# A change to a kernel

A Trainium2 kernel in Tile. Each change is traced through the code before it is run; then its result is given, and at the end why.

## The inputs

From the reference program:

~~~python
D_MODEL = 1024
BATCH = 1
SEQ = 256
DEPTH = 2
MLA_HEADS = 4
MLA_NOPE = 128
MLA_ROPE = 64
MLA_V = 128
MLA_Q_RANK = 384
MLA_KV_RANK = 256
ROPE_THETA = 10000.0
DIFF_HEADS = 4
DIFF_QK = 64
DIFF_V = 2 * DIFF_QK
MIX_WIDTH = MLA_HEADS * MLA_V + DIFF_HEADS * DIFF_V
IN_SIZES = (MLA_Q_RANK, MLA_KV_RANK, MLA_ROPE,
            DIFF_HEADS * 2 * DIFF_QK, DIFF_HEADS * 2 * DIFF_QK, DIFF_HEADS * DIFF_V)
IN_COLS = MLA_Q_RANK + MLA_KV_RANK + MLA_ROPE + 3 * DIFF_HEADS * 2 * DIFF_QK
NUM_BUCKETS = 32
MAX_DISTANCE = 128
D_FF_DENSE = 2816
N_EXPERTS = 8
TOP_K = 2
D_FF_EXPERT = 3584
N_DENSE = (DEPTH + 1) // 2
N_MOE = DEPTH // 2
DN_ALPHA = (2 * DEPTH) ** 0.25
DN_BETA = (8 * DEPTH) ** -0.25
BLOCK_Q = 128
PLE_DIM = 256
N_EVEN = (DEPTH + 1) // 2
N_ODD = DEPTH // 2
RG_WIDTH = 512
RG_BLOCKS = 8
RG_BLOCK = RG_WIDTH // RG_BLOCKS
RG_CONV = 4
RG_C = 8.0
ML_HEADS = 4
ML_HEAD_DIM = 128
ML_WIDTH = ML_HEADS * ML_HEAD_DIM
ML_CONV = 4
ML_CHUNK = 64
AT_HEADS = 16
def setup_inputs(seed=0):
    out = dict(first_inputs(seed))
    for name, value in second_inputs(seed + 1).items():
        if name != "x":
            out[name + "_2"] = value
    return out
def setup_inputs(seed=0):
    import zlib
    import numpy as np
    out = dict(_drawn_inputs(seed))
    spreads = {}
    factors = {'mla_q_norm': 8.0,
     'mla_kv_norm': 8.0,
     'diff_lambda': 2.745,
     'diff_norm': 6.262,
     'norm_ple_2': 5.795,
     'rg_b_a_2': 8.0,
     'rg_b_x_2': 8.0,
     'ml_conv_b_2': 7.6,
     'at_q_norm_2': 8.0,
     'at_k_norm_2': 8.0,
     'at_sinks_2': 52.279,
     'ff_conv_b_2': 4.494}
    for name, (base, spread) in spreads.items():
        noise = np.random.default_rng([zlib.crc32(name.encode()), seed]).standard_normal(out[name].shape)
        drawn = base * np.exp(spread * noise) if base else spread * noise
        out[name] = __import__('jax').numpy.asarray(drawn.astype(out[name].dtype))
    for name, factor in factors.items():
        out[name] = (out[name] * factor).astype(out[name].dtype)
    return out
~~~

## The kernel

This version passes the check below. Parts that the changes do not touch are left out, as marked.

~~~python
import heapq
import math
from contextlib import ExitStack
import concourse.bass as bass
import concourse.tile as tile
from concourse import mybir
from concourse._compat import with_exitstack
F32 = mybir.dt.float32
F32R = mybir.dt.float32r
I32 = mybir.dt.int32
AF = mybir.ActivationFunctionType
ALU = mybir.AluOpType
AX = mybir.AxisListType
ADD, SUB, MUL, MAX = ALU.add, ALU.subtract, ALU.mult, ALU.max
P = 128
D = 1024
KD = D // P
S = 256
NT = S // P
DN_ALPHA = 4.0 ** 0.25
LAMBDA_INIT = [0.8 - 0.6 * math.exp(-0.3 * l) for l in range(2)]
C_COLS = 704
CW = 352
FF_DENSE = 2816
FF_EXP = 3584
N_EXP = 8
NEG = -1e30
MAGIC = 0x5F3759DF
RAW_BUFS, W_BUFS, S_BUFS, X_BUFS, ROW_BUFS, SM_BUFS = 5, 4, 40, 8, 2, 20
EXP_FLOATS = 3 * D * FF_EXP
CST = {}
def _cst_layout():
    at = 0
    for name, n in (("ident", 128), ("mask", 256), ("band", 256), ("uincl", 128), ("ustrict", 128),
                    ("sstrict", 128), ("ones", 128), ("iota", 256), ("ropetm", 128), ("tri", 128),
                    ("invf", 32)):
        CST[name] = (at, at + n)
        at += n
    return at
CST_COLS = _cst_layout()
PP = {}
def _pp_layout():
    at = 0
    for name, n in (("dnorm", 2), ("hy_b", 16), ("rg_w", 16), ("rg_b", 4), ("rg_ba", 4), ("rg_bx", 4),
                    ("rg_lam", 4), ("ml_w", 32), ("ml_b", 8), ("ml_n", 4), ("ff_w", 144), ("ff_b", 48)):
        PP[name] = (at, at + n)
        at += n
    return at
PP_COLS = _pp_layout()
ROWS = ["ln1_g0", "ln1_b0", "ln2_g0", "ln2_b0", "ln1_g1", "ln1_b1", "ln2_g1", "ln2_b1",
        "mix0", "ffn0", "ple0", "mix1", "ffn1", "ple1", "c0", "c1", "hyvo", "misc"]
class Ops:
    def __init__(self, nc, tc, sb, psum, wpack, rows):
        self.nc, self.tc, self.sb, self.psum = nc, tc, sb, psum
        self.wpack, self.rows = wpack, rows
        self.at = 0
        self.ahead, self.parts, self.ready = [], [], []
        self.clock, self.seq, self.pending = 0, 0, []
    def later(self, n, fn, *args):
        self.seq += 1
        heapq.heappush(self.pending, (self.clock + n, self.seq, fn, args))
    def tick(self):
        self.clock += 1
        while self.pending and self.pending[0][0] <= self.clock:
            _, _, fn, args = heapq.heappop(self.pending)
            fn(*args)
    def drain(self):
        while self.pending:
            self.clock = max(self.clock, self.pending[0][0])
            _, _, fn, args = heapq.heappop(self.pending)
            fn(*args)
    def prefetch(self, n, F):
        self.ahead = [self.raw(F) for _ in range(n)]
    def raw(self, F):
        if self.ahead:
            t = self.ahead.pop(0)
            assert t.shape[-1] == F
            return t
        t = self.sb.tile([P, 2048], F32, tag="raw", name="raw", bufs=RAW_BUFS)
        self.nc.sync.dma_start(t[:, :F], self.wpack[self.at:self.at + P * F].rearrange("(p f) -> p f", p=P))
        self.at += P * F
        return t[:, :F]
    def split(self, src, hi, lo):
        self.nc.scalar.copy(hi, src)
        self.nc.vector.tensor_tensor(lo, src, hi.bitcast(F32), op=SUB)
    def wsplit(self, src):
        n = src.shape[-1]
        hi = self.sb.tile([P, 1024], F32R, tag="wh", name="wh", bufs=W_BUFS)
        lo = self.sb.tile([P, 1024], F32R, tag="wl", name="wl", bufs=W_BUFS)
        self.split(src, hi[:, :n], lo[:, :n])
        return hi[:, :n], lo[:, :n]
    def _split_next(self, F, n):
        if not self.parts:
            raw = self.raw(F)
            self.parts = [raw[:, c:min(F, c + n)] for c in range(0, F, n)]
        return self.wsplit(self.parts.pop(0))
    def half(self, F, n=1024):
        return self.ready.pop(0) if self.ready else self._split_next(F, n)
    def presplit(self, count, F, n=1024):
        for _ in range(count):
            self.ready.append(self._split_next(F, n))
    def mm3(self, out, lh, ll, rh, rl, start, stop):
        self.nc.tensor.matmul(out, ll, rh, start=start, stop=False)
        self.nc.tensor.matmul(out, lh, rl, start=False, stop=False)
        self.nc.tensor.matmul(out, lh, rh, start=False, stop=stop)
    def ps(self, name="ps"):
        return self.psum.tile([P, 512], F32, tag="ps", name=name, bufs=8)
    def slot(self, dt=F32, name="s"):
        return self.sb.tile([P, 512], dt, tag="s", name=name, bufs=S_BUFS)
    def xtile(self, dt=F32, name="x"):
        return self.sb.tile([P, D], dt, tag="x", name=name, bufs=X_BUFS)
    def row(self, name, n=D):
        t = self.sb.tile([P, D], F32, tag="row", name="row_" + name, bufs=ROW_BUFS)
        i = ROWS.index(name)
        src = self.rows[i:i + 1, :n]
        self.nc.gpsimd.dma_start(t[:, :n], bass.AP(tensor=src.tensor, offset=src.offset, ap=[[0, P], [1, n]]))
        return t[:, :n]
    def small(self, n, name="sm", dt=F32):
        return self.sb.tile([P, 32], dt, tag="sm", name=name, bufs=SM_BUFS)[:, :n]
    def rsqrt(self, v, m, eps, scale=1.0, final=1.0):
        nc = self.nc
        c = (256.0 / 3.0) / final
        w = self.small(m, "rs_w")
        nc.vector.tensor_scalar(w, v, -scale * c * c, -eps * c * c, op0=MUL, op1=ADD)
        y = self.small(m, "rs_y")
        nc.vector.tensor_scalar(y.bitcast(I32), w.bitcast(I32), -0.5, float(MAGIC - 2 ** 30), op0=MUL, op1=ADD)
        z = self.small(m, "rs_z")
        def residual():
            if m == 1:
                nc.vector.scalar_tensor_tensor(z, y, w, y, op0=MUL, op1=MUL)
            else:
                nc.vector.tensor_tensor(z, y, y, op=MUL)
                nc.vector.tensor_tensor(z, z, w, op=MUL)
        residual()
        nc.vector.scalar_tensor_tensor(y, z, 3.0, y, op0=ADD, op1=MUL)
        residual()
        nc.vector.scalar_tensor_tensor(z, z, 40.0 / 3.0, z, op0=ADD, op1=MUL)
        nc.vector.scalar_tensor_tensor(y, z, 80.0, y, op0=ADD, op1=MUL)
        return y
    def new_xT(self, name):
        return XT([self.slot(F32R, f"{name}{i}").rearrange("p (k s) -> p k s", k=2) for i in range(8)])
    def to_xT(self, y, t, X, ident):
        nc = self.nc
        c = slice(t * P, (t + 1) * P)
        for g in range(2):
            pt = self.ps("ptr")
            for k in range(4):
                nc.tensor.transpose(pt[:, k * P:(k + 1) * P], y[:, (4 * g + k) * P:(4 * g + k + 1) * P], ident)
            for h in range(2):
                p3 = pt[:, h * S:(h + 1) * S].rearrange("p (k q) -> p k q", k=2)
                self.split(p3, X.hi[2 * g + h][:, :, c], X.lo[2 * g + h][:, :, c])
    def gemm(self, lhs, parts, nt, head=0, mid=None, skew=0):
        seq = []
        for banks, ks, first, last, w, done in parts:
            kh = 1024 // w
            for i in range(0, len(ks), 2 * kh):
                grp = ks[i:i + 2 * kh]
                for j in range(0, len(grp), kh):
                    kk = grp[j:j + kh]
                    seq.append((banks, kk, w, len(grp) * w, kh * w, first, last, done if kk[-1] == ks[-1] else None))
        held = []
        N = len(seq)
        def emit(items, ts):
            for t in ts:
                for (banks, kk, w, _, _, first, last, _), hi, lo in items:
                    for j, k in enumerate(kk):
                        lh, ll = lhs(k, t)
                        self.mm3(banks[t][:, :w], lh, ll, hi[:, j * w:(j + 1) * w], lo[:, j * w:(j + 1) * w],
                                 k == first, k == last)
# ... lines 170 to 187 left out
    def banks(self, nt=NT):
        return [self.ps("pg") for _ in range(nt)]
    def gemm_cm(self, hi, lo, K, X, out):
        for k in range(K):
            self.mm3(out, hi[:, k * P:(k + 1) * P], lo[:, k * P:(k + 1) * P], X.Hk(k), X.Lk(k), k == 0, k == K - 1)
class XT:
    def __init__(self, tiles):
        self.hi, self.lo = tiles[:4], tiles[4:]
    def Hk(self, k):
        return self.hi[k // 2][:, k % 2, :]
    def Lk(self, k):
        return self.lo[k // 2][:, k % 2, :]
    def __call__(self, k, t):
        c = slice(t * P, (t + 1) * P)
        return self.Hk(k)[:, c], self.Lk(k)[:, c]
class Pairs(XT):
    def __init__(self, hi, lo):
        self.hi, self.lo = ([s.rearrange("p (k s) -> p k s", k=2) for s in v] for v in (hi, lo))
@with_exitstack
def net_kernel(ctx, tc, a, out, taps=None, upto=99):
    nc = tc.nc
    v, act, pe = nc.vector, nc.scalar, nc.tensor
    sb = ctx.enter_context(tc.tile_pool(name="sb", bufs=1))
    psum = ctx.enter_context(tc.tile_pool(name="psum", bufs=1, space=bass.MemoryType.PSUM))
    dram = ctx.enter_context(tc.tile_pool(name="dram", bufs=1, space=bass.MemoryType.DRAM))
    o = Ops(nc, tc, sb, psum, a["wpack"], a["rows"])
    ALLK = list(range(KD))
# ... lines 215 to 219 left out
    def tap(name, ap):
        if taps and name in taps:
            nc.gpsimd.dma_start(taps[name], ap)
    X0 = o.new_xT("x0T")
    for g in range(2):
        xin = sb.tile([P, 4, S], F32, tag="raw", name="xin", bufs=RAW_BUFS)
# ... lines 226 to 228 left out
    cst = sb.tile([P, CST_COLS], F32, tag="cst", name="cst")
    act.dma_start(cst, a["cst"])
    pp = sb.tile([P, PP_COLS], F32, tag="pp", name="pp")
    act.dma_start(pp, a["pp"])
    C = {k: cst[:, u:w] for k, (u, w) in CST.items()}
    Q = {k: pp[:, u:w] for k, (u, w) in PP.items()}
    ident = C["ident"]
    x0 = [o.xtile(name=f"x_{t}") for t in range(NT)]
    bias = sb.tile([P, 4, S], F32, tag="bias", name="bias")
    def bias_rows():
        for t in range(NT):
            nc.gpsimd.dma_start(x0[t], a["x"][tsl(t), :])
        oneh = o.slot(name="oneh")
        nc.gpsimd.dma_start(oneh[:33, :384], a["oneh"])
        relb = o.small(4, "relb")
        v.memset(relb[32:33, :], NEG)
        nc.gpsimd.dma_start(relb[:32, :], a["relb"])
        pb = o.ps("pbias")
        pe.matmul(pb[:4, :384], relb[:33, :], oneh[:33, :384], start=True, stop=True)
        brow = o.slot(name="brow")
        v.tensor_copy(brow[:4, :384], pb[:4, :384])
        bdram = dram.tile([4, 384], F32, tag="bd", name="bdram")
        nc.gpsimd.dma_start(bdram, brow[:4, :384])
        flip = o.slot(name="flip")
        nc.gpsimd.dma_start(flip[:, :P], a["flip"])
        bf = [o.slot(name="bf") for _ in range(2)]
        for g in range(2):
            nc.gpsimd.dma_start(pair(bf[g]), bass.AP(tensor=bdram.tensor, offset=bdram.offset + 768 * g,
                                                     ap=[[1, P], [384, 2], [1, S]]))
        def finish():
            for g in range(2):
                pb = o.ps("pbias")
                pe.matmul(pb, flip[:, :P], bf[g], start=True, stop=True)
                v.tensor_copy(bias[:, 2 * g:2 * g + 2, :], pair(pb))
        o.later(8, finish)
    class LayerNorm:
        def __init__(self, x, gname, bname):
            self.x, self.out, self.st = x, [None] * NT, [None] * NT
            self.G, self.B = o.row(gname), o.row(bname)
        def acc(self, t, n, bank):
            if self.out[t] is None:
                self.out[t], self.st[t] = o.xtile(name="r"), o.small(12, "bn")
            r = self.out[t][:, nsl(n)]
            v.scalar_tensor_tensor(r, self.x[t][:, nsl(n)], DN_ALPHA, bank, op0=MUL, op1=ADD)
            self.stat(t, n)
        def stat(self, t, n):
            v.bn_stats(self.st[t][:, n * 6:(n + 1) * 6], self.out[t][:, nsl(n)])
        def fin(self, t):
            r = self.out[t]
            mv = o.small(2, "mv")
            v.bn_aggr(mv, self.st[t])
            rstd = o.rsqrt(mv[:, 1:2], 1, 1e-5)
            for n in range(2):
                c = nsl(n)
                v.scalar_tensor_tensor(r[:, c], r[:, c], mv[:, 0:1], self.G[:, c], op0=SUB, op1=MUL)
                v.scalar_tensor_tensor(r[:, c], r[:, c], rstd, self.B[:, c], op0=MUL, op1=ADD)
            return r
    class RmsNorm:
        def __init__(self, x, gname, comb=None):
            self.x, self.out, self.ss, self.y = x, [None] * NT, [None] * NT, [None] * NT
            self.G = o.row(gname)
            self.comb = comb or (lambda dst, t, n, bank: v.tensor_tensor(dst, x[t][:, nsl(n)], bank, op=ADD))
        def acc(self, t, n, bank):
            if self.out[t] is None:
                self.out[t] = o.xtile(name="xn")
            self.comb(self.out[t][:, nsl(n)], t, n, bank)
            self.stat(t, n)
        def stat(self, t, n):
            if self.ss[t] is None:
                self.ss[t], self.y[t] = o.small(3, "rss"), o.xtile(name="rmy")
            act.activation(self.y[t][:, nsl(n)], self.out[t][:, nsl(n)], AF.Square, scale=1.0 / 32,
                           accum_out=self.ss[t][:, n:n + 1])
        def fin(self, t):
            y, ss = self.y[t], self.ss[t]
            v.tensor_tensor(ss[:, 2:3], ss[:, 0:1], ss[:, 1:2], op=ADD)
            rstd = o.rsqrt(ss[:, 2:3], 1, 1e-6)
            for n in range(2):
                c = nsl(n)
                v.scalar_tensor_tensor(y[:, c], self.out[t][:, c], rstd, self.G[:, c], op0=MUL, op1=MUL)
            return y
    def boundary(norm, accs, nxt):
        X = o.new_xT("nT")
        accs(0)
        y0 = norm.fin(0)
        if nxt:
            o.presplit(2, *nxt)
        o.to_xT(y0, 0, X, ident)
        accs(1)
        y1 = norm.fin(1)
        return X, lambda: o.to_xT(y1, 1, X, ident)
    def proj(lhs, K, norm, nxt, mid=None):
        b = [o.banks(), o.banks()]
        ks = list(range(K))
        def first():
            for t in range(NT):
                o.later(2, norm.acc, t, 0, b[0][t])
        o.gemm(lhs, [(b[0], ks, 0, K - 1, 512, first), (b[1], ks, 0, K - 1, 512, None)], NT,
               head=4 if mid else 0, mid=mid, skew=4)
        o.drain()
        return boundary(norm, lambda t: norm.acc(t, 1, b[1][t]), nxt)
    def proj_late(lhs, early, late, norm, nxt):
        b = [o.banks(), o.banks()]
        o.gemm(lhs, [(b[0], early, early[0], -1, 512, None), (b[1], early, early[0], -1, 512, None)], NT)
        o.drain()
        o.gemm(lhs, [(b[0], late, -1, late[-1], 512, None), (b[1], late, -1, late[-1], 512, None)], NT, skew=4)
        def accs(t):
            for n in range(2):
                norm.acc(t, n, b[n][t])
        return boundary(norm, accs, nxt)
    def softmax_exp(e, mx, den, bias_col):
        act.activation(e, e, AF.Exp, bias=bias_col, accum_out=den)
    def mixer1(l, X, mid):
        mg = o.new_xT("mgT")
        Gc = o.row(f"c{l}", 640)
        lamr = o.row("misc")
        ls = o.small(8, "lam")
        dng = o.small(1, "dng")
        def lam_chain():
            lt = o.slot(name="lamt")
            for j in range(2):
                u = l * S + 2 * j * 64
                v.tensor_tensor(lt[:, j * 64:(j + 1) * 64], lamr[:, u:u + 64], lamr[:, u + 64:u + 128], op=MUL)
                v.tensor_reduce(ls[:, j:j + 1], lt[:, j * 64:(j + 1) * 64], axis=AX.X, op=ADD)
            act.activation(ls[:, 2:4], ls[:, 0:2], AF.Exp)
            v.tensor_tensor(ls[:, 4:5], ls[:, 3:4], ls[:, 2:3], op=SUB)
            v.tensor_scalar(ls[:, 5:6], ls[:, 4:5], LAMBDA_INIT[l], None, op0=SUB)
            v.tensor_scalar(dng, Q["dnorm"][:, l:l + 1], 1.0 - LAMBDA_INIT[l], None, op0=MUL)
        neglam = ls[:, 5:6]
        cs = [o.xtile(name=f"c{t}") for t in range(NT)]
        ss = o.small(4, "css")
        for n in range(2):
            bc = o.banks()
            o.gemm(X, [(bc, ALLK, 0, KD - 1, CW, None)], NT, head=4 if n == 0 and mid else 0, mid=mid)
            def copy_c(n=n, bc=bc):
                for t in range(NT):
                    if n == 0:
                        act.copy(cs[t][:, :CW], bc[t][:, :CW])
                    else:
                        v.tensor_copy(cs[t][:, CW:C_COLS], bc[t][:, :CW])
            o.later(2, copy_c)
# ... lines 369 to 371 left out
        CQ, CKV = Pairs(*cq), Pairs(*ckv)
# ... lines 373 to 397 left out
        def c_transpose(t):
            c, cols = cs[t], tsl(t)
            pa, pb = o.ps("pca"), o.ps("pcb")
            for k in range(3):
                pe.transpose(pa[:, k * P:(k + 1) * P], c[:, k * P:(k + 1) * P], ident)
            pe.transpose(pa[:, 384:512], krs[t][:, 0:128], ident)
            for k in range(2):
                pe.transpose(pb[:, k * P:(k + 1) * P], c[:, 384 + k * P:384 + (k + 1) * P], ident)
            def evac():
                o.split(pair(pa[:, :S]), CQ.hi[0][:, :, cols], CQ.lo[0][:, :, cols])
                o.split(pa[:, S:384], CQ.hi[1][:, 0, cols], CQ.lo[1][:, 0, cols])
                o.split(pair(pb[:, :S]), CKV.hi[0][:, :, cols], CKV.lo[0][:, :, cols])
                v.tensor_copy(krz[0:64, 0, cols], pa[0:64, 384:512])
                v.tensor_copy(krz[64:128, 1, cols], pa[64:128, 384:512])
# ... lines 412 to 418 left out
        def put_dqk(ch, pc):
            if ch < 4:
                act.copy(dq[ch // 2][:, hsl(ch % 2)], pc)
            else:
                z = pair(kz[ch - 4])
                act.copy(z[0:64, 0, :], pc[0:64, :])
                v.tensor_copy(z[64:128, 1, :], pc[64:128, :])
# ... lines 426 to 434 left out
        def diff_logits(h, t):
            L = P * (t + 1)
            pl = o.ps("pdl")
            pl3 = pair(pl[:, :2 * L])
            z = pair(kz[h])
            pe.matmul(pl3, dq[h // 2][:, (h % 2) * S + t * P:(h % 2) * S + (t + 1) * P], z[:, :, :L], start=True, stop=True)
            e = pair(o.slot(name="de")[:, :2 * L])
            mx = o.small(8, "dmx")
# ... lines 443 to 449 left out
        def diff_mix(h, t, e, mx):
            v.reciprocal(mx[:, 6:8], mx[:, 4:6])
            v.tensor_tensor(mx[:, 7:8], mx[:, 7:8], neglam, op=MUL)
            v.tensor_scalar(e[:, 1, :], e[:, 1, :], mx[:, 7:8], None, op0=MUL)
            v.scalar_tensor_tensor(e[:, 0, :], e[:, 0, :], mx[:, 6:7], e[:, 1, :], op0=MUL, op1=ADD)
            o.later(1, diff_transpose, h, t, e)
        def diff_transpose(h, t, e):
            L = P * (t + 1)
            pt = o.ps("pdt")
            for b in range(t + 1):
                pe.transpose(pt[:, tsl(b)], e[:, 0, tsl(b)], ident)
            aT = o.slot(name="daT")[:, :L]
            act.copy(aT, pt[:, :L])
            o.later(1, diff_pv, h, t, aT)
        def diff_pv(h, t, aT):
            if pos[t] is None:
                pos[t] = o.ps("pdo")
            for b in range(t + 1):
                pe.matmul(pos[t][:, tsl(h)], aT[:, tsl(b)], dv[b][:, tsl(h)], start=b == 0, stop=b == t)
            done[t] += 1
            if done[t] == 4:
                o.later(1, diff_norm, t)
        def diff_norm(t):
            po = pos[t]
            sq = o.slot(name="dsq")
            s4 = o.small(4, "ds4")
            for h in range(4):
                act.activation(sq[:, tsl(h)], po[:, tsl(h)], AF.Square, scale=P ** -0.5, accum_out=s4[:, h:h + 1])
            r4 = o.rsqrt(s4, 4, 1e-5)
            v.tensor_tensor(heads(sq, 4), heads(po, 4), r4[:, :, None].to_broadcast([P, 4, P]), op=MUL)
            o.later(1, diff_outT, t, sq)
        def diff_outT(t, sq):
            pt = o.ps("pdT")
            for h in range(4):
                pe.transpose(pt[:, tsl(h)], sq[:, tsl(h)], ident)
            for g in range(2):
                p3 = pair(pt[:, hsl(g)])
                hi, lo = mg.hi[2 + g][:, :, tsl(t)], mg.lo[2 + g][:, :, tsl(t)]
                act.activation(hi, p3, AF.Copy, scale=dng)
                v.scalar_tensor_tensor(lo, p3, dng, hi.bitcast(F32), op0=MUL, op1=SUB)
# ... lines 490 to 496 left out
        def put_dv():
            for t in range(NT):
                act.copy(dv[t], bv[t])
# ... lines 500 to 507 left out
        def put_qr():
            tq = o.slot(name="tq")
            b2 = [P, 2, S]
            v.tensor_tensor(pair(qr), pair(pqr[0]), cosT[:, 0:1, :].to_broadcast(b2), op=MUL)
            v.tensor_tensor(pair(tq), pair(pqr[1]), cosT[:, 1:2, :].to_broadcast(b2), op=MUL)
            v.tensor_tensor(qr, qr, tq, op=ADD)
        for g in range(4):
# ... lines 515 to 519 left out
            if g < 2:
                pqr.append(pq)
                if g == 1:
                    o.later(1, put_qr)
            else:
                o.later(1, lambda g=g, pq=pq: act.copy(qn[g - 2], pq))
            o.tick()
# ... lines 527 to 540 left out
        def put_vm():
            for t in range(NT):
                act.copy(vm[t], bv2[t])
# ... lines 544 to 548 left out
        def mla_logits(h, t, pT):
            L = P * (t + 1)
            u = (h % 2) * S
            pl = o.ps("pml")[:, :L]
            pe.matmul(pl, qn[h // 2][:, u + t * P:u + (t + 1) * P], kn[h // 2][:, u:u + L], start=True, stop=False)
            pe.matmul(pl, qr[:, (h // 2) * S + t * P:(h // 2) * S + (t + 1) * P], krz[:, h % 2, :L], start=False, stop=True)
            e = o.slot(name="me")[:, :L]
            mx = o.small(4, "mmx")
# ... lines 557 to 561 left out
        def mla_norm(h, t, e, mx, pT):
            v.reciprocal(mx[:, 3:4], mx[:, 2:3])
            v.tensor_scalar(e, e, mx[:, 3:4], None, op0=MUL)
            o.later(0.5, mla_transpose, h, t, e, pT)
        def mla_transpose(h, t, e, pT):
            L = P * (t + 1)
            pt = o.ps("pmt")
            for b in range(t + 1):
                pe.transpose(pt[:, tsl(b)], e[:, tsl(b)], ident)
            act.copy(pT[:, 0:128] if t == 0 else pT[:, 128:384], pt[:, :L])
            o.later(0.5, mla_pv, h, t, pT)
        def mla_pv(h, t, pT):
            g, j = divmod(h, 2)
            if pmo[g] is None:
                pmo[g] = o.ps("pmo")
            for b in range(t + 1):
                src = pT[:, 0:128] if t == 0 else pT[:, 128 + b * P:128 + (b + 1) * P]
                pe.matmul(pmo[g][:, j * S + t * P:j * S + (t + 1) * P], vm[b][:, tsl(h)], src, start=b == 0, stop=b == t)
            mdone[g] += 1
            if mdone[g] == 4:
                o.later(0.5, lambda: o.split(pair(pmo[g]), mg.hi[g], mg.lo[g]))
# ... lines 583 to 591 left out
    def ffn_up(lhs, F, nt, mid=None):
        hT = {}
        def unit(ci, w, pg, pu):
            sg = [None] * nt
            pt = [None] * nt
            def silu():
                for t in range(nt):
                    sg[t] = o.slot(name="sg")
                    act.activation(sg[t][:, :w], pg[t][:, :w], AF.Silu)
            def mul():
                for t in range(nt):
                    v.tensor_tensor(sg[t][:, :w], sg[t][:, :w], pu[t][:, :w], op=MUL)
            def transpose():
                for t in range(nt):
                    pt[t] = o.ps("pht")
                    for b in range(w // P):
                        pe.transpose(pt[t][:, tsl(b)], sg[t][:, tsl(b)], ident)
            def evac():
                for t in range(nt):
                    hi, lo = o.slot(F32R, "hh"), o.slot(F32R, "hl")
                    o.split(pt[t][:, :w], hi[:, :w], lo[:, :w])
                    hT[ci, t] = hi, lo
            return silu, mul, transpose, evac
        for ci, c0 in enumerate(range(0, F, 512)):
# ... lines 616 to 618 left out
            first = ci == 0 and mid
            o.gemm(lhs, [(pg, ALLK, 0, KD - 1, w, None)], nt, head=4 if first else 0, mid=mid if first else None)
            o.later(2, silu)
            o.gemm(lhs, [(pu, ALLK, 0, KD - 1, w, None)], nt)
# ... lines 623 to 625 left out
        def get(k, t):
            hi, lo = hT[k // 4, t]
            return hi[:, tsl(k % 4)], lo[:, tsl(k % 4)]
        return get
    def moe(x, X):
# ... lines 631 to 668 left out
        pp_ = o.ps("ppos")
        nc.tensor.matmul(pp_[:, 0:8], C["ustrict"], sel[:, 0:8], start=True, stop=True)
        nc.tensor.matmul(pp_[:, 8:16], C["ones"], sel[:, 0:8], start=True, stop=False)
        nc.tensor.matmul(pp_[:, 8:16], C["ustrict"], sel[:, 8:16], start=False, stop=True)
        nc.tensor.matmul(pp_[:, 16:24], C["ones"], sel[:, 0:8], start=True, stop=False)
        nc.tensor.matmul(pp_[:, 16:24], C["ones"], sel[:, 8:16], start=False, stop=True)
        cnt = o.small(2, "cnt")
        v.tensor_reduce(cnt[:, 0:1], pp_[:, 16:24], axis=AX.X, op=MAX)
# ... lines 677 to 687 left out
        def rest(e, at):
            dd, xg, sg, hs, y, dt = z2[0], z2[1:3], z2[3], z2[4:11], z2[11:13], z2[13]
            def weights():
                nonlocal at
                for c in range(2):
                    w = w2[wn[0] % 3]
                    wn[0] += 1
                    src = a["wpack"][at:at + P * 2048].rearrange("(p f) -> p f", p=P)
                    nc.sync.dma_start(w, src[:, c * D:(c + 1) * D])
                    yield w
                at += P * 2048
# ... lines 699 to 707 left out
            for ch in range(FF_EXP // 512):
# ... lines 709 to 718 left out
                for b in range(4):
                    nc.tensor.transpose(p2[2][:, b * P:(b + 1) * P], sg[:, b * P:(b + 1) * P], ident)
                v.tensor_copy(hs[ch], p2[2])
            K = FF_EXP // P
# ... lines 723 to 731 left out
            for t in range(NT):
                nc.tensor.transpose(p2[2][:, t * P:(t + 1) * P], dd[:, t * P:(t + 1) * P], ident)
            v.tensor_copy(dt[:, :S], p2[2][:, :S])
            for t in range(NT):
                for n in range(2):
                    c = slice(n * 512, (n + 1) * 512)
                    nc.tensor.matmul(p2[3], dt[:, t * P:(t + 1) * P], y[n], start=True, stop=True)
                    v.scalar_tensor_tensor(r[t][:, c], p2[3], gate[:, t * 8 + e:t * 8 + e + 1], r[t][:, c], op0=MUL, op1=ADD)
        at0 = o.at
        o.prefetch(RAW_BUFS - 2, 2048)
        most = nc.values_load(cnti[0:1, 0:1], min_val=0, max_val=S)
        tc.no_sync_barrier()
        with tc.If(most > P):
            for e in range(N_EXP):
                rest(e, at0 + e * EXP_FLOATS)
# ... lines 747 to 751 left out
        def dispatch(pr, at):
            dd, dt = o.slot(F32R, "dd"), o.slot(F32R, "dt")
            Xp = o.new_xT("xp")
            def onehot():
                for t in range(NT):
                    for j in range(2):
                        e = 2 * pr + j
                        v.tensor_scalar(dd[:, t * S + j * P:t * S + (j + 1) * P], C["iota"][:, :P],
                                        pos[:, t * 8 + e:t * 8 + e + 1], None, op0=ALU.is_equal)
            def gather(k2, src, dst, eng):
                pg = o.ps("pgat")
                for j in range(2):
                    k = 2 * k2 + j
                    for t in range(NT):
                        pe.matmul(pg[:, hsl(j)], src[t][:, tsl(k)], dd[:, hsl(t)], start=t == 0, stop=t == NT - 1)
                o.later(1, act.copy if eng == 0 else v.tensor_copy, dst[k2], pair(pg))
            def back():
                pt = o.ps("pdt")
                for j in range(2):
                    for t in range(NT):
                        pe.transpose(pt[:, j * S + t * P:j * S + (t + 1) * P],
                                     dd[:, t * S + j * P:t * S + (j + 1) * P].bitcast(F32), ident)
                o.later(1, act.copy, dt, pt)
            o.later(at, onehot)
# ... lines 776 to 780 left out
        def combine(e, dt, py):
# ... lines 782 to 786 left out
            def back(t, n):
                pc = o.ps("pcomb")
                lt = dt[:, j * S + t * P:j * S + (t + 1) * P]
                pe.matmul(pc, lt, yl[n], start=True, stop=False)
                pe.matmul(pc, lt, yh[n], start=False, stop=True)
                o.later(1, lambda: v.scalar_tensor_tensor(r[t][:, nsl(n)], pc, gate[:, t * 8 + e:t * 8 + e + 1],
                                                          r[t][:, nsl(n)], op0=MUL, op1=ADD))
            for t in range(NT):
                for n in range(2):
                    o.later(2, back, t, n)
        nxt = dispatch(0, 0)
        o.drain()
        K = FF_EXP // P
        for e in range(N_EXP):
            if e % 2 == 0:
                Xp, dt = nxt
            hT = ffn_up(lambda k, t: Xp(k, e % 2), FF_EXP, 1)
            if e % 2 and e + 1 < N_EXP:
# ... lines 805 to 829 left out
    def hy_mixer(X, mid):
# ... lines 831 to 841 left out
        def put_v():
            for t in range(NT):
                v.tensor_tensor(vv[t], bv[t], vo[:, :512], op=ADD)
# ... lines 845 to 876 left out
        def ml_rows(h):
            pR = o.ps("pR")
            bc = [P, P]
            for i, (ts, cum, mat) in enumerate(((0, nlogf, "uincl"), (0, logf, "sstrict"), (1, nlogf, "uincl"))):
                pe.matmul(pR[:, tsl(i)], z[:, ts * 8 + h:ts * 8 + h + 1].to_broadcast(bc), ident, start=True, stop=False)
                pe.matmul(pR[:, tsl(i)], cum[:, ts * 4 + h:ts * 4 + h + 1].to_broadcast(bc), C[mat], start=False, stop=True)
            o.later(1, ml_weights, h, pR)
        def ml_weights(h, pR):
            for t in range(NT):
                L = P * (t + 1)
                w = o.slot(name="mlw")[:, :L]
                i = t * 4 + h
                v.tensor_tensor(w, pR[:, P * t:P * t + L], C["mask"][:, S - L:S], op=ADD)
                v.tensor_reduce(mt[:, i:i + 1], w, axis=AX.X, op=MAX)
                v.tensor_scalar(nm[:, i:i + 1], mt[:, i:i + 1], -1.0, None, op0=MUL)
                act.activation(w, w, AF.Exp, bias=nm[:, i:i + 1])
                Ws[h, t] = w
        def ml_floor():
            pB = o.ps("pB")
            for t in range(NT):
                pe.matmul(pB[:, t * 4:(t + 1) * 4], C["uincl"], logf[:, t * 4:(t + 1) * 4], start=True, stop=True)
            v.tensor_tensor(mt[:, 0:8], mt[:, 0:8], pB[:, 0:8], op=ADD)
            act.activation(emn, mt[:, 0:8], AF.Exp, scale=-1.0)
# ... lines 900 to 907 left out
        def conv4(zt, acc, w, b):
            act.activation(acc, zt, AF.Identity, bias=b, scale=w[:, 3:4])
            for d in range(1, 4):
                v.scalar_tensor_tensor(acc[:, d:], zt[:, :S - d], w[:, 3 - d:4 - d], acc[:, d:], op0=MUL, op1=ADD)
        def put_z(ch, pz):
# ... lines 913 to 919 left out
            if ch < 4:
                conv4(zt, c2(xc, c), Q["rg_w"][:, c * 4:c * 4 + 4], Q["rg_b"][:, c:c + 1])
            else:
                c = ch - 8
                conv4(zt, c2(qk, c), Q["ml_w"][:, c * 4:c * 4 + 4], Q["ml_b"][:, c:c + 1])
        def chunk(ch):
            hi, lo = o.half(2048)
            pz = o.ps("pz")[:, :S]
            o.gemm_cm(hi, lo, KD, X, pz)
            o.later(2, put_z, ch, pz)
            o.tick()
        def rg_gate(c):
            pg = o.ps("prg")
            for j in range(2):
                pe.matmul(pg[:, hsl(j)], rgw[:, j * 512 + c * P:j * 512 + (c + 1) * P], c2(xc, c), start=True, stop=True)
            def sig():
                act.activation(c2(rr, c), pg[:, :S], AF.Sigmoid, bias=Q["rg_ba"][:, c:c + 1])
                act.activation(c2(ri, c), pg[:, S:], AF.Sigmoid, bias=Q["rg_bx"][:, c:c + 1])
            o.later(1, sig)
        def rg_exp():
            for c in range(4):
                act.activation(c2(aa, c), c2(rr, c), AF.Exp, scale=sp[:, 4 + c:5 + c])
                act.activation(c2(rr, c), c2(rr, c), AF.Tanh, scale=sp[:, 8 + c:9 + c])
        def rg_u(g):
            v.tensor_tensor(ri[g], ri[g], xc[g], op=MUL)
            v.tensor_tensor(xc[g], aa[g], aa[g], op=MUL)
            v.scalar_tensor_tensor(rr[g], xc[g], 1.0, rr[g], op0=ADD, op1=MUL)
            v.tensor_scalar(rr[g], rr[g], 2.0 ** -100, None, op0=MAX)
            act.activation(rr[g], rr[g], AF.Sqrt)
        def rg_scan(g):
            v.tensor_tensor(ri[g], ri[g], rr[g], op=MUL)
            for j in range(2):
                v.tensor_tensor_scan(rr[g][:, hsl(j)], aa[g][:, hsl(j)], ri[g][:, hsl(j)], 0.0, op0=MUL, op1=ADD)
        def rg_out(g):
            v.tensor_tensor(rr[g], rr[g], gg[g], op=MUL)
            o.split(pair(rr[g]), mg.hi[g], mg.lo[g])
        def silus():
            for s in qk:
                act.activation(s, s, AF.Silu)
# ... lines 959 to 972 left out
        def ml_logits(h, t):
            L = P * (t + 1)
            pq = o.ps("pqk")[:, :L]
            pe.matmul(pq, c2(qk, h)[:, tsl(t)], c2(qk, 4 + h)[:, :L], start=True, stop=True)
            sw = o.slot(name="sw")[:, :L]
            v.scalar_tensor_tensor(sw, pq, P ** -0.5, Ws[h, t], op0=MUL, op1=MUL, accum_out=dens[t][:, h:h + 1])
            o.later(1, ml_transpose, h, t, sw)
        def ml_transpose(h, t, sw):
            L = P * (t + 1)
            pt = o.ps("pswT")
            for b in range(t + 1):
                pe.transpose(pt[:, tsl(b)], sw[:, tsl(b)], ident)
            sT = o.slot(name="swT")[:, :L]
            act.copy(sT, pt[:, :L])
            o.later(1, ml_pv, h, t, sT)
        def ml_pv(h, t, sT):
            if pns[t] is None:
                pns[t] = o.ps("pnum")
            for b in range(t + 1):
                pe.matmul(pns[t][:, tsl(h)], sT[:, tsl(b)], vv[b][:, tsl(h)], start=b == 0, stop=b == t)
            done[t] += 1
            if done[t] == 4:
                o.later(1, ml_norm, t)
# ... lines 996 to 1012 left out
        def ml_outT(t, hm):
            pt = o.ps("phT")
            for h in range(4):
                pe.transpose(pt[:, tsl(h)], hm[:, tsl(h)], ident)
            for h in range(4):
                g = Q["ml_n"][:, h:h + 1]
                hi, lo = mg.hi[2 + h // 2][:, h % 2, tsl(t)], mg.lo[2 + h // 2][:, h % 2, tsl(t)]
                act.activation(hi, pt[:, tsl(h)], AF.Copy, scale=g)
                v.scalar_tensor_tensor(lo, pt[:, tsl(h)], g, hi.bitcast(F32), op0=MUL, op1=SUB)
# ... lines 1022 to 1028 left out
        def put_o():
            for t in range(NT):
                v.tensor_tensor(so[t], bo[t], vo[:, 512:], op=ADD)
                act.activation(so[t], so[t], AF.Sigmoid)
# ... lines 1033 to 1037 left out
        while any(f is rg_out for _, _, f, _ in o.pending):
            o.tick()
        return mg
    def ple_pre(l):
# ... lines 1042 to 1054 left out
        def put():
            for t in range(NT):
                for n in range(2):
                    act.copy(res[t][:, nsl(n)], pb[t][n])
        o.later(1, put)
        return res
    def conv_ffn(l, X, norm, nxt):
        hh = [o.slot(F32R, "fh") for _ in range(12)]
        hl = [o.slot(F32R, "fl") for _ in range(12)]
        def unit(ch, pz):
            i = l * 24 + ch
            w = Q["ff_w"][:, i * 3:i * 3 + 3]
            acc = o.slot(name="facc")
            g, h = acc[:, :S], acc[:, S:]
            act.activation(g, pz[0], AF.Identity, bias=Q["ff_b"][:, i:i + 1], scale=w[:, 2:3])
            for d in range(1, 3):
                v.scalar_tensor_tensor(g[:, d:], pz[0][:, :S - d], w[:, 2 - d:3 - d], g[:, d:], op0=MUL, op1=ADD)
            act.activation(g, g, AF.Gelu_apprx_tanh)
            v.tensor_tensor(h, g, pz[1], op=MUL)
            o.split(h, hh[ch // 2][:, hsl(ch % 2)], hl[ch // 2][:, hsl(ch % 2)])
        for ch in range(24):
# ... lines 1076 to 1082 left out
            o.later(1, unit, ch, pz)
        return proj(Pairs(hh, hl), 24, norm, nxt)
    def ple_comb(x, pes):
        def comb(dst, t, n, bank):
            gt = o.slot(name="gt")
            act.activation(gt, bank, AF.Sigmoid)
            v.tensor_tensor(gt, gt, pes[t][:, nsl(n)], op=MUL)
            v.tensor_tensor(dst, x[t][:, nsl(n)], gt, op=ADD)
        return comb
    def rope2_tables():
# ... lines 1093 to 1104 left out
        for step in (2.0 ** -5, 2.0 ** -13, 2.0 ** -21, 0.0):
            part = math.floor(left / step) * step if step else left
            left -= part
            v.scalar_tensor_tensor(ang, kk, -part, ang, op0=MUL, op1=ADD)
# ... lines 1109 to 1125 left out
    def swa_mixer(X, mid):
# ... lines 1127 to 1138 left out
        def rope(dst, src, t, qk, n):
            T = [tab[:, ((t * 2 + qk) * 4 + i) * 32:((t * 2 + qk) * 4 + i + 1) * 32][:, None, :].to_broadcast([P, n, 32])
                 for i in range(4)]
            s3, d3 = (ap.rearrange("p (h d) -> p h d", d=64) for ap in (src, dst))
            tm = o.slot(name="rtmp")[:, :n * 64].rearrange("p (h d) -> p h d", d=64)
            v.tensor_tensor(d3[:, :, :32], s3[:, :, :32], T[0], op=MUL)
            v.tensor_tensor(tm[:, :, :32], s3[:, :, 32:], T[1], op=MUL)
            v.tensor_tensor(d3[:, :, 32:], s3[:, :, 32:], T[2], op=MUL)
            v.tensor_tensor(tm[:, :, 32:], s3[:, :, :32], T[3], op=MUL)
            v.tensor_tensor(d3[:, :, :32], d3[:, :, :32], tm[:, :, :32], op=SUB)
            v.tensor_tensor(d3[:, :, 32:], d3[:, :, 32:], tm[:, :, 32:], op=ADD)
# ... lines 1150 to 1166 left out
        def k_transpose(t, kd):
            pt = o.ps("pakT")
            for h in range(4):
                pe.transpose(pt[:, tsl(h)], kd[:, tsl(h)], ident)
            def evac():
                for h in range(4):
                    zz = pair(kz[h])
                    act.copy(zz[0:64, 0, tsl(t)], pt[0:64, tsl(h)])
                    v.tensor_copy(zz[64:128, 1, tsl(t)], pt[64:128, tsl(h)])
            o.later(1, evac)
        def put_q(n, t, b):
            sq = o.slot(name="qsq")
            act.activation(sq, b, AF.Square, scale=0.125)
            i = t * 16 + n * 8
            v.tensor_reduce(sc[:, i:i + 8], heads(sq, 8), axis=AX.X, op=ADD)
            qr = o.slot(name="aqr")
            rope(qr, b, t, 0, 8)
            rq[n, t] = o.rsqrt(sc[:, i:i + 8], 8, 1e-6, final=0.125)
            o.later(1.5, q_transpose, n, t, qr)
        def q_transpose(n, t, qr):
            pt = o.ps("paqT")
            for j in range(4):
                pe.transpose(pt[:, tsl(j)], qr[:, tsl(j)], ident)
            qs[n, t] = o.slot(name="aqT")
            o.later(0.5, lambda: act.copy(qs[n, t], pt))
        pao, adone = [None] * 4, [0] * 4
        def at_logits(j, t, pTs):
            L = P * (t + 1)
            pl = pair(o.ps("pal")[:, :2 * L])
            pe.matmul(pl, qs[j // 4, t][:, tsl(j % 4)], pair(kz[j // 2])[:, :, :L], start=True, stop=True)
            e = pair(o.slot(name="ae")[:, :2 * L])
            mk = C["mask"][:, P:] if t == 0 else C["band"]
            mx = o.small(10, "amx")
            sk = snk[:, 2 * j:2 * j + 2]
# ... lines 1201 to 1211 left out
        def at_norm(j, t, e, mx, pTs):
            v.tensor_tensor(mx[:, 4:6], mx[:, 4:6], mx[:, 6:8], op=ADD)
            v.reciprocal(mx[:, 8:10], mx[:, 4:6])
            for i in range(2):
                v.tensor_scalar(e[:, i, :], e[:, i, :], mx[:, 8 + i:9 + i], None, op0=MUL)
            o.later(0.6, at_transpose, j, t, e, pTs)
        def at_transpose(j, t, e, pTs):
            L = P * (t + 1)
            pt = o.ps("paT")
            for i in range(2):
                for b in range(t + 1):
                    pe.transpose(pt[:, i * L + b * P:i * L + (b + 1) * P], e[:, i, tsl(b)], ident)
            pT = o.slot(name="apT")
            act.copy(pT[:, :2 * L], pt[:, :2 * L])
            o.later(0.6, at_pv, j, t, pT)
        def at_pv(j, t, pT):
            L = P * (t + 1)
# ... lines 1229 to 1244 left out
        for n in range(2):
            bq = o.banks()
            o.gemm(X, [(bq, ALLK, 0, KD - 1, 512, None)], NT)
            for t in range(NT):
                o.later(1 + t, put_q, n, t, bq[t])
            base = 5 if n == 0 else 5
            for i in range(8):
                o.later(base + 0.5 * i, at_logits, 4 * n + i // 2, 1 - i % 2, None)
        while adone[0] < 4 or adone[1] < 4:
            o.tick()
        o.tick()
        return mg
    def taps2(n, x):
        tap(f"x{n}", x[0])
        tap(f"x{n}b", x[1])
    def body():
        bias_rows()
        w512, wcm, wc = (2048, 1024), (2048, 1024), (4 * CW, 2 * CW)
        late4, early4 = [0, 1, 2, 3], [4, 5, 6, 7]
        def flush(norm, mid):
            mid()
            return norm.out
        x, X, mid = x0, X0, None
        for l in range(2):
            mg = mixer1(l, X, mid)
            norm = LayerNorm(x, f"ln1_g{l}", f"ln1_b{l}")
            X, mid = proj_late(mg, early4, late4, norm, w512 if upto >= 1 + 2 * l and l == 0 else None)
            x = norm.out
            taps2(1 + 2 * l, x)
            if upto < 1 + 2 * l:
                mid()
                return x
            if l == 0:
                hT = ffn_up(X, FF_DENSE, NT, mid)
                norm = LayerNorm(x, "ln2_g0", "ln2_b0")
                X, mid = proj(hT, FF_DENSE // P, norm, wc if upto >= 2 else None)
                x = norm.out
                taps2(2, x)
                if upto < 2:
                    mid()
                    return x
        mid()
        r = moe(x, X)
        pes = ple_pre(0) if upto >= 4 else None
        ln = LayerNorm(None, "ln2_g1", "ln2_b1")
        ln.out = r
        ln.st = [o.small(12, "bn") for _ in range(NT)]
        norm = RmsNorm(None, "mix0")
        norm.out = r
        def accs(t):
            for n in range(2):
                ln.stat(t, n)
            ln.fin(t)
            for n in range(2):
                norm.stat(t, n)
        X, mid = boundary(norm, accs, w512 if upto >= 4 else None)
        x = r
        taps2(4, x)
        for l in range(2):
            if upto < 4 + 3 * l:
                mid()
                return x
            if l == 0:
                mg = hy_mixer(X, mid)
            else:
                mg = swa_mixer(X, mid)
            norm = RmsNorm(x, f"ffn{l}")
            X, mid = proj_late(mg, [0, 1, 2, 3], [4, 5, 6, 7], norm, wcm if upto >= 5 + 3 * l else None)
            x = norm.out
            taps2(5 + 3 * l, x)
            if upto < 5 + 3 * l:
                mid()
                return x
            if l == 1:
                pes = ple_pre(1)
            mid()
            norm = RmsNorm(x, f"ple{l}")
            X, mid = conv_ffn(l, X, norm, w512 if upto >= 6 + 3 * l else None)
            x = norm.out
            taps2(6 + 3 * l, x)
            if upto < 6 + 3 * l:
                mid()
                return x
            if l == 0:
                norm = RmsNorm(x, "mix1", ple_comb(x, pes))
                X, mid = proj(X, KD, norm, w512 if upto >= 7 else None, mid)
                x = norm.out
                taps2(7, x)
        comb = ple_comb(x, pes)
        xo = [o.xtile(name="xo") for _ in range(NT)]
        b = [o.banks(), o.banks()]
        def last(t, n):
            dst = xo[t][:, nsl(n)]
            comb(dst, t, n, b[n][t])
            nc.sync.dma_start(out[tsl(t), nsl(n)], dst)
        def first():
            for t in range(NT):
                o.later(2, last, t, 0)
        o.gemm(X, [(b[0], ALLK, 0, KD - 1, 512, first), (b[1], ALLK, 0, KD - 1, 512, None)], NT, head=4, mid=mid, skew=4)
        o.drain()
        for t in range(NT):
# ... lines 1346 to 1351 left out
def _tm(W, k0, kn, c0, cn):
    return W[k0 * P:(k0 + kn) * P, c0:c0 + cn].reshape(kn, P, cn).transpose(1, 0, 2).reshape(P, kn * cn)
def _cm(W, chunks):
    K = W.shape[0] // P
    return [W[:, c].reshape(K, P, P).transpose(1, 0, 2).reshape(P, K * P) for c in chunks]
def _gemm_blocks(W, K, c0, w):
    kper = 2048 // w
    return [_tm(W, k, min(kper, K - k), c0, w) for k in range(0, K, kper)]
def _swiglu_blocks(wg, wu, wd, F):
    out = []
    for c0 in range(0, F, 512):
        w = min(512, F - c0)
        out += _gemm_blocks(wg, KD, c0, w) + _gemm_blocks(wu, KD, c0, w)
    return out + _gemm_blocks(wd, F // P, 0, 512) + _gemm_blocks(wd, F // P, 512, 512)
def _expert_blocks(wg, wu, wd):
    out = []
    for c0 in range(0, FF_EXP, 512):
        out += _gemm_blocks(wg, KD, c0, 512) + _gemm_blocks(wu, KD, c0, 512)
    return out + [_tm(wd, k, 2, 0, D) for k in range(0, FF_EXP // P, 2)]
def _blocks(np, i):
    cat = lambda bs: np.concatenate(bs, axis=1)
    out = []
    def mixer1(l):
        W = i["w_in"][l]
# ... lines 1376 to 1399 left out
    def ple(l):
        out.append(_tm(i["ple_w_proj_2"][l], 0, 2, 0, D))
    def mix_out(W):
        for k0 in (0, 4):
            for n in range(2):
                out.append(_tm(W, k0, 4, n * 512, 512))
    def proj(W, K):
        for n in range(2):
            out.extend(_gemm_blocks(W, K, n * 512, 512))
    def ffn(l):
        W = i["ff_w_up_2"][l]
        for c in range(24):
            out.append(cat(_cm(W, [slice(c * P, (c + 1) * P), slice(3072 + c * P, 3072 + (c + 1) * P)])))
        proj(i["ff_w_down_2"][l], 24)
        proj(i["ple_w_gate_2"][l], KD)
    ple(0)
    W = i["hy_w_in_2"][0]
# ... lines 1417 to 1425 left out
    W = i["at_w_qkv_2"][0]
# ... lines 1427 to 1432 left out
def _constants(np):
# ... lines 1434 to 1437 left out
    def put(name, v):
        u, w = CST[name]
        c[:, u:w] = v
    put("ident", p == j)
    put("mask", np.where(j2 <= P + p, 0.0, NEG))
    put("band", np.where((j2 > p) & (j2 <= p + P), 0.0, NEG))
# ... lines 1444 to 1476 left out
    def put(name, v):
        u, w = PP[name]
        pp[:, u:w] = v
    def cols(v):
        return v.reshape(-1, P).T
# ... lines 1482 to 1496 left out
    def row(name, v):
        rows[ROWS.index(name), :v.size] = v.reshape(-1)
# ... lines 1499 to 1522 left out
def kernel(**inputs):
    import numpy as np
    import concourse.bacc as bacc
    from concourse.bass_utils import run_bass_kernel_spmd
    nc = bacc.Bacc("TRN2", target_bir_lowering=False, num_devices=1)
    m = _layout(np, {k: np.asarray(v) for k, v in inputs.items()})
    arrays, args = {}, {}
    for name, v in m.items():
        v = np.ascontiguousarray(v)
        arrays[f"in_{name}"] = v
        args[name] = nc.dram_tensor(f"in_{name}", v.shape, mybir.dt.from_np(v.dtype), kind="ExternalInput").ap()
    out = nc.dram_tensor("out_0_dram", (S, D), F32, kind="ExternalOutput").ap()
    with tile.TileContext(nc) as tc:
        net_kernel(tc, args, out)
    r = run_bass_kernel_spmd(nc, [arrays], core_ids=[0])
    return r.results[0]["out_0_dram"].reshape(1, S, D)
~~~

## The check

Each version is built for the chip and then run in the instruction-level simulator with its race detector on. The run must end, and the outputs must be finite and agree with the reference within bounds. A version can fail by a data race, a semaphore race, a deadlock, NaN or inf, wrong values, a read of memory that it has not written, or a refusal by the build. The simulator fills memory that was never written with NaN and refuses most reads of bytes that still belong to an earlier tile. Tile gives a tile its slot at its first write; tiles of one tag take their slots in the order in which the code first writes them, while other ready work may be reordered; a deadlock over slots is found when the kernel is built.

## Change 1, to the kernel above

~~~diff
--- before.py
+++ after.py
@@ -1,6 +1,6 @@
 import heapq
 import math
-from contextlib import ExitStack
+from contextlib import ExitStack, nullcontext
 import concourse.bass as bass
 import concourse.tile as tile
 from concourse import mybir
@@ -281,7 +281,7 @@
             for n in range(2):
                 c = nsl(n)
                 v.scalar_tensor_tensor(r[:, c], r[:, c], mv[:, 0:1], self.G[:, c], op0=SUB, op1=MUL)
-                v.scalar_tensor_tensor(r[:, c], r[:, c], rstd, self.B[:, c], op0=MUL, op1=ADD)
+                self.end = v.scalar_tensor_tensor(r[:, c], r[:, c], rstd, self.B[:, c], op0=MUL, op1=ADD)
             return r
     class RmsNorm:
         def __init__(self, x, gname, comb=None):
@@ -304,17 +304,18 @@
             rstd = o.rsqrt(ss[:, 2:3], 1, 1e-6)
             for n in range(2):
                 c = nsl(n)
-                v.scalar_tensor_tensor(y[:, c], self.out[t][:, c], rstd, self.G[:, c], op0=MUL, op1=MUL)
+                self.end = v.scalar_tensor_tensor(y[:, c], self.out[t][:, c], rstd, self.G[:, c], op0=MUL, op1=MUL)
             return y
-    def boundary(norm, accs, nxt):
+    def boundary(norm, accs, nxt, strict=True):
         X = o.new_xT("nT")
         accs(0)
         y0 = norm.fin(0)
-        if nxt:
-            o.presplit(2, *nxt)
-        o.to_xT(y0, 0, X, ident)
-        accs(1)
-        y1 = norm.fin(1)
+        with tc.issue_after(norm.end.ins) if strict else nullcontext():
+            o.to_xT(y0, 0, X, ident)
+            if nxt:
+                o.presplit(2, *nxt)
+            accs(1)
+            y1 = norm.fin(1)
         return X, lambda: o.to_xT(y1, 1, X, ident)
     def proj(lhs, K, norm, nxt, mid=None):
         b = [o.banks(), o.banks()]
@@ -1297,7 +1298,7 @@
             ln.fin(t)
             for n in range(2):
                 norm.stat(t, n)
-        X, mid = boundary(norm, accs, w512 if upto >= 4 else None)
+        X, mid = boundary(norm, accs, w512 if upto >= 4 else None, False)
         x = r
         taps2(4, x)
         for l in range(2):
~~~

### Trace

**Step 1. The diff, hunk by hunk.**
- Import: adds `nullcontext` beside `ExitStack`.
- `LayerNorm.fin`: the last `scalar_tensor_tensor` result is kept in `self.end`. Operands are unchanged.
- `RmsNorm.fin`: the same, for the write of `y`.
- `boundary`: gains `strict=True`. `to_xT(y0)` now precedes `presplit` (tags `ps`, X in `s`; then `raw`, `wh`, `wl`). With strict, everything from `to_xT` to `norm.fin(1)` is traced inside `tc.issue_after(norm.end.ins)`.
- `body`: the boundary after `moe` passes `False`.

**Step 2. Names and Python order.** `with A if strict else B:` parses as one conditional expression, so `norm.end.ins` is evaluated only when strict. By then `y0 = norm.fin(0)` has run its loop n = 0, 1, so `end` is the n = 1 instruction on VectorE for t = 0. `norm.fin(1)` rebinds `end` inside the block, after the context took its argument. `proj` and `proj_late` call with three arguments and get True. The wrapper's `.ins` attribute is builder behaviour outside the printed lines; nothing printed contradicts it.

**Step 3. Does moving `presplit` change which weights are read?** `raw` advances `self.at`, so any other consumer between the old and new place would shift the stream. `to_xT` calls only `ps`, `transpose` and `split`, not `wsplit`. `boundary` does not tick, so no pending function runs there. `ready` receives the same two parts in the same order: for `(2048, 1024)`, one raw tile cut at 0 and 1024; for `(4*CW, 2*CW)`, 1408 columns cut at 0 and 704. The order of `wpack` reads is intact.

**Step 4. Do first writes change order within a tag?** `to_xT` first-writes two `ps` banks and the eight X tiles of tag `s`. `presplit` first-writes `raw` (one tile), `wh` (two) and `wl` (two). The sets are disjoint. `accs(1)` may write `s` (`gt`), `x` and `sm`, but it followed `to_xT` before as well. Every tag keeps its sequence of first writes; no tile or byte is added.

**Step 5. What edges does the context add?** It adds a NoSync edge to `norm.end` from each VectorE instruction in the block: the lo subtractions of `to_xT` and `presplit`, and the VectorE parts of `accs(1)` and `fin(1)`. ScalarE copies, PE transposes and DMAs receive none. These edges only restrict order, and Tile's data dependencies still carry the waits, so no race arises from them. The question is a cycle: can `norm.end`, or anything it needs, wait for a VectorE instruction in the block? That needs a tile first written before `norm.end` whose slot is freed only by an access inside the block, or by a later one that depends on a VectorE instruction of the block.

**Step 6. Tag `row`, 2 slots.** `fin(0)` reads `self.G` and perhaps `self.B`. In strict boundaries with LayerNorm, its two rows follow rows such as `Gc` and `lamr`, whose readers in the mixer feed the results that `proj_late` multiplies, or the previous norm's G and B, last read by an earlier `fin(1)`. With RmsNorm only one row is taken. None of those earlier readers is in the current block.

The boundary after `moe` is different. `ln` holds two rows (`ln2_g1`, `ln2_b1`), and `RmsNorm(None, "mix0")` asks for a third. Its slot is freed after `ln.fin(1)`, traced in `accs(1)`. There `norm.fin(0)`, which reads `mix0`, needs an instruction of the block. With the edge this would be a cycle: `ln.fin(1)` after `norm.end`, `norm.end` after the row DMA, the DMA after `ln.fin(1)`. This call passes `False`, so `nullcontext()` closes it.

**Step 7. Can the non-strict boundary still be ordered?** `norm.fin(0)`'s last operation waits for `mix0`, and `ln.fin(1)` must be scheduled ahead of it. The `sm` tiles of `norm.fin(0)` (`rs_w`, `rs_y`, `rs_z`) are first written by `rsqrt`, which needs `ss`, not G, so they do not hold back `mv` of `ln.fin(1)`. The `rmy` tile of t = 0 is first written by `norm.stat(0, 0)`, before `accs(1)` writes that of t = 1. `to_xT`'s banks and X slots come ahead of nothing that `ln.fin(1)` takes: it uses `sm` and writes `r` in place. So `ln.fin(1)` can be ready before `norm.fin(0)` ends, and the moved `presplit` touches none of this.

**Step 8. Tag `x`, 8 slots, in strict boundaries.** The fullest printed case is an RmsNorm with `pes` alive: x 2, `pes` 2, `xn` 2, `rmy` 2, making 8. In `proj`, `first` schedules `acc(t, 0)` for both t, so all four new tiles are first written before the block. They need earlier tiles to have left: the x before the present one, read last in the previous boundary's accumulations, and the previous `rmy` tiles, read last by the two `to_xT` calls. The second is `mid`, called directly or handed to the next gemm with `head=4`, in either case before `first` and outside the present block. The old x is read by `acc(1, 1)` inside the block, but its slots are not needed, since 8 fits. In `proj_late` t = 1 is allocated inside the block, later than `norm.end`. `res` lies in a partly left-out function; two tiles follow from `res[t][:, nsl(n)]` being D wide.

**Step 9. `sm`, `s` and PSUM.** Between `st[1]` or `ss[1]` and `norm.end` only a handful of small tiles appear (`mv`, three of `rsqrt`) against 20. In `s`, `gt` of `accs(0)` is two tiles against 40; the weight splits held for `conv_ffn` are 24 and their readers are matmuls before the accumulations. For PSUM, `proj_late` holds four banks, and neither `accs(0)` nor `fin(0)` takes a bank after them. The `ptr` banks are taken inside the block and total at most six with the four. No backward wait appears.

**Step 10. Weight slots.** `presplit`'s VectorE subtraction now stands behind `norm.end`. Its `wh`/`wl` slots (4 each) wait for earlier matmuls, on which `norm.end` already depends in the forward direction. Matmuls using the new pair come later than the boundary. No instruction feeding `fin(0)` waits for the new pair.

**Step 11. Values.** Every arithmetic instruction has the same operands; `y0` is complete before the transposes by data dependency, and `X` is read only through gemm after the split. Results are the same bits.

**Step 12. Weighing.** The riskiest place is the row slot of `mix0`, where the edge would close a cycle; the argument `False` in that call closes it. The remaining doubt is the builder interface (`.ins`, `issue_after`) and unseen slot holders. The forecast is that the version passes.

Verdict before the run: it passes the check (chance of passing: 90 in 100).

### Result

The version passed the check.

## Why change 1 passed

A near version deadlocked:

~~~text
DeadlockException: Deadlock detected!
Tile row_mix0_15715 (needed by I-15716, InstDMACopy from kernel.py::116) is waiting for a slot of tag 'row' of pool 'sb' (bufs=2); all of that tag's slots are held by row_ln2_b1_15711, row_ln2_g1_15709.
Tile raw_16298 (needed by I-16299, InstDMACopy from kernel.py::80) is waiting for a slot of tag 'raw' (without tag= or offset=, a tile's tag is its name) of pool 'sb' (bufs=5); all of that tag's slots are held by raw_15778, raw_15845, raw_15994, raw_16096, raw_16192.
[cut]
~~~

From that version to this one:

~~~diff
--- before.py
+++ after.py
@@ -1,5 +1,5 @@
 import heapq
 import math
-from contextlib import ExitStack
+from contextlib import ExitStack, nullcontext
 import concourse.bass as bass
 import concourse.tile as tile
@@ -307,9 +307,9 @@
                 self.end = v.scalar_tensor_tensor(y[:, c], self.out[t][:, c], rstd, self.G[:, c], op0=MUL, op1=MUL)
             return y
-    def boundary(norm, accs, nxt):
+    def boundary(norm, accs, nxt, strict=True):
         X = o.new_xT("nT")
         accs(0)
         y0 = norm.fin(0)
-        with tc.issue_after(norm.end.ins):
+        with tc.issue_after(norm.end.ins) if strict else nullcontext():
             o.to_xT(y0, 0, X, ident)
             if nxt:
@@ -1299,5 +1299,5 @@
             for n in range(2):
                 norm.stat(t, n)
-        X, mid = boundary(norm, accs, w512 if upto >= 4 else None)
+        X, mid = boundary(norm, accs, w512 if upto >= 4 else None, False)
         x = r
         taps2(4, x)
~~~

The change holds because the one boundary that cannot accept the new edge is called with `False`. After `moe`, `ln` takes rows `ln2_g1` and `ln2_b1`, and `RmsNorm(None, "mix0")` asks for a third, while `ROW_BUFS` is 2. The `mix0` DMA can only start once one of these slots is free, and `ln.fin(1)`, traced in `accs(1)`, still reads both `self.G` and `self.B`. `norm.fin(0)` multiplies by `mix0`, so its last instruction needs that read to come first.

With `issue_after(norm.end.ins)` around `accs(1)`, each VectorE instruction of `ln.fin(1)` would stand behind that last instruction: a cycle. The near version did this without exception. Its message says `row_mix0_15715` waits for a slot of tag `row` (bufs=2), held by `row_ln2_b1_15711` and `row_ln2_g1_15709`. The `raw_16298` line is likely a consequence: the raw weights wait behind stalled splits.

Here `with ... if strict else nullcontext()` adds no edge for that call, so `ln.fin(1)` may run ahead, free a row slot and let `mix0` load. The earlier kernel had no such edge. The other boundaries take one norm each, so, as far as the printed lines show, the row slots they take are freed by earlier work and do not need the block. The rule is in the message (slots) and in the code (the edge).

On a chip. No chip run of this version is shown, and a pass in the simulator leaves that open.

The trace in hindsight. Step 6 decided it: it named the `mix0` row, the two held slots and the `False` that removes the edge, and the near version's message confirms that cycle.

Four statements are false. Step 9: "`gt` of `accs(0)` is two tiles". `ple_comb` reaches `boundary` only through `proj`, whose `accs(0)` is `norm.acc(t, 1, b[1][t])`, so it is one tile. The same step calls the 24 slots of `conv_ffn` "weight splits"; `hh` and `hl` hold the split of the activation `h`, and split weights are in `wh` and `wl`. Step 10: earlier matmuls "on which `norm.end` already depends". `norm.end` is the t = 0 chain and reads banks of t = 0; matmuls of t = 1 read the same weight slots and write `banks[1]`. They need no VectorE work of the block. Step 11's "only through gemm" has to include `gemm_cm`, through which `chunk` in `hy_mixer` reads `X`.

Steps 6, 8 and 9 leaned on left-out mixer and gemm lines. The pass settles the `.ins` doubt and the unseen slot holders for the build.

To carry over. When an ordering edge is put on a block of traced instructions, check at every call whether the edge's anchor needs a tile whose slot is freed only by an instruction in that block, as with a third `row` tile on two slots.
